# A change to a kernel

A Trainium2 kernel in raw Bass. Each change is traced through the code before it is run; then its result is given, and at the end why.

## The inputs

From the reference program:

~~~python
D_MODEL = 1024
BATCH = 1
SEQ = 512
DEPTH = 2
N_A_LAYERS = DEPTH // 2
N_B_LAYERS = DEPTH - N_A_LAYERS
SSM_EXPAND = 2
D_INNER = SSM_EXPAND * D_MODEL
SSM_HEAD_DIM = 64
SSM_HEADS = D_INNER // SSM_HEAD_DIM
SSM_GROUPS = 4
SSM_STATE = 128
CONV_WIDTH = 4
CHUNK = 256
CONV_DIM = D_INNER + 2 * SSM_GROUPS * SSM_STATE
SSM_IN_DIM = D_INNER + CONV_DIM + SSM_HEADS
MLA_HEADS = 16
QK_NOPE = 64
QK_ROPE = 32
V_HEAD = 64
Q_LORA = 384
KV_LORA = 256
ROPE_BASE = 10000.0
Q_BLOCK = 128
MLA_IN_DIM = Q_LORA + MLA_HEADS * V_HEAD
EPS = 1e-6
DEPTH_2 = 1
CHUNK_2 = 128
A_WIDTH = D_MODEL
A_HEADS = 8
A_HEAD_DIM = A_WIDTH // A_HEADS
B_WIDTH = D_MODEL
B_GROUPS = 16
B_GROUP_DIM = B_WIDTH // B_GROUPS
CONV_WIDTH_2 = 3
D_FF = ((8 * D_MODEL // 3 + 127) // 128) * 128
N_IN = 2 * A_WIDTH + 3 * B_WIDTH + 2 * D_MODEL
_drawn_inputs = setup_inputs
def setup_inputs(seed=0):
    out = dict(first_inputs(seed))
    for name, value in second_inputs(seed + 1).items():
        if name != "x":
            out[name + "_2"] = value
    return out
def setup_inputs(seed=0):
    import zlib
    import numpy as np
    out = dict(_drawn_inputs(seed))
    spreads = {}
    factors = {'g_pre': 3.906,
     'ssm_conv_b': 4.161,
     'ssm_g_out': 6.064,
     'kv_g_in': 8.0,
     'kv_g_latent': 8.0,
     'mla_g_q': 8.0,
     'g_final': 82.313,
     'sgu_norm_2': 100.375,
     'sgu_b_2': 92.041,
     'ffn2_norm_2': 20.116,
     'ssm_D': 2.926,
     'ffn1_norm_2': 8.0,
     'mix_norm_2': 3.879,
     'conv_w_2': 3.138,
     'w_proj_b_2': 3.172}
    for name, (base, spread) in spreads.items():
        noise = np.random.default_rng([zlib.crc32(name.encode()), seed]).standard_normal(out[name].shape)
        drawn = base * np.exp(spread * noise) if base else spread * noise
        out[name] = __import__('jax').numpy.asarray(drawn.astype(out[name].dtype))
    for name, factor in factors.items():
        out[name] = (out[name] * factor).astype(out[name].dtype)
    return out
~~~

## The kernel

This version passes the check below. Parts that the changes do not touch are left out, as marked.

~~~python
from collections import defaultdict
from contextlib import ExitStack
import numpy as np
import concourse.bass as bass
from concourse import mybir
F32 = mybir.dt.float32
F32R = mybir.dt.float32r
BF16 = mybir.dt.bfloat16
I32 = mybir.dt.int32
ACT = mybir.ActivationFunctionType
ALU = mybir.AluOpType
AX = mybir.AxisListType
D = 1024
S = 512
# ... lines 15 to 17 left out
NR = 4
NS = 3
# ... lines 20 to 34 left out
def vec_columns():
    at, out = 0, {}
# ... lines 37 to 56 left out
def unit_order():
    seq = [("ssm_in", 40)]
    seq += [("ssm_in", n) for n in conv_units(0)]
    for units in pair_units():
        seq += [("ssm_in", n) for n in units]
    seq += [("ssm_in", 14), ("ssm_in", 15)]
    seq += [("ssm_out_a", k) for k in range(8)]
    seq += [("ssm_out_b", n) for n in range(8)]
# ... lines 65 to 71 stand in the diff
            seq += [(f + "_in", j), (f + "_in", FT + j)]
        seq += [(f + "_out", 3 * c + n) for c in range(8) for n in range(3)]
        if f == "ffn1":
            seq += [("mix_v", n) for n in range(8)]
            seq += [("mix_in", n) for n in range(8)]
            for j in range(8):
                seq += [("mix_in", 16 + j), ("mix_in", 24 + j), ("mix_in", 8 + j)]
            for j in range(8):
# ... lines 80 to 85 stand in the diff
        nonlocal no
        no += 1
        now = [x for x in due if x[0] <= no]
        side = []
# ... lines 90 to 114 left out
    def unit(n):
# ... lines 116 to 160 left out
class Sem:
# ... lines 162 to 164 left out
    def next(self):
        self.n += 1
        return self.h, self.n
# ... lines 168 to 171 left out
    def up(self):
        self.n += 1
        return self.h
class Waits:
# ... lines 176 to 178 left out
    def wait_ge(self, sem, value):
        if self.met.get(sem.name, 0) < value:
            self.met[sem.name] = value
            self.engine.wait_ge(sem, value)
class Banks:
    def __init__(self):
        self.bank, self.full, self.empty, self.before, self.top = {}, {}, {}, {}, {}
    def place(self, key, bank, full, empty):
        self.bank[key], self.full[key], self.empty[key] = bank, full, empty
        self.before[key] = self.top.get(bank)
        self.top[bank] = key
class Ring:
    def __init__(self, ids):
        self.ids, self.at = ids, 0
    def next(self):
        b = self.ids[self.at % len(self.ids)]
        self.at += 1
        return b
class Squares:
    def __init__(self):
        self.slot, self.square, self.folded, self.gone = {}, {}, {}, {}
        self.n, self.turn, self.last = 0, 0, [None, None]
    def add(self, key):
# ... lines 202 to 214 left out
def build_in(nc, dr, out, top):
    def sem(name):
        return top.enter_context(nc.semaphore(name))
    def sb(name, shape, dt=F32, stack=top):
        return stack.enter_context(nc.sbuf_tensor(name, shape, dt))
    raw = [sb(f"raw{i}", [128, 1024]) for i in range(NR)]
    wr = [sb(f"wr{i}", [128, 1024], F32R) for i in range(NS)]
    wl = [sb(f"wl{i}", [128, 1024], F32R) for i in range(NS)]
# ... lines 223 to 227 left out
    TB = sb("TB", [128, S])
    RS = sb("RS", [128, S])
# ... lines 230 to 238 left out
    PB = [top.enter_context(nc.psum_tensor(f"pb{i}", [128, S], F32)) for i in range(8)]
    ph = ExitStack()
# ... lines 241 to 245 left out
    before = sb("before", [128, 128], F32, ph2)
# ... lines 247 to 263 left out
    ph2.close()
    ph.close()
    CQ = sb("CQ", [128, 2, 3, S], F32R, ph)
# ... lines 267 to 279 stand in the diff
    ph.close()
    HRS, HLS, GAS, UPS = [], [], [], []
    ph = ExitStack()
    HRS.append(sb("ffn1HR", [128, FT, S], F32R, ph))
    HLS.append(sb("ffn1HL", [128, FT, S], F32R, ph))
# ... lines 285 to 308 left out
    def col(name, i=0):
        at = cols[name][0] + i
        return vec[:, at:at + 1]
    s_raw = [sem(f"s_raw{i}") for i in range(NR)]
    s_x = [sem(f"s_x{i}") for i in range(KT)]
    s_vec, s_pos, s_bias, s_ws, s_out = sem("s_vec"), sem("s_pos"), sem("s_bias"), sem("s_ws"), sem("s_out")
    s_hi, s_lo, s_unit = sem("s_hi"), sem("s_lo"), sem("s_unit")
    s_xhi, s_xlo = sem("s_xhi"), sem("s_xlo")
    s_res = sem("s_res")
    s_sq, s_fold, s_sums, s_sv = sem("s_sq"), sem("s_fold"), sem("s_sums"), sem("s_sv")
    s_groot, s_root, s_spread, s_rs, s_vroot = [sem("s_" + n) for n in ("groot", "root", "spread", "rs", "vroot")]
    s_const, s_warm = sem("s_const"), sem("s_warm")
    a_step, v_step, g_step = Chain(sem("s_act_step")), Chain(sem("s_dve_step")), Chain(sem("s_pool_step"))
    s_dtev, s_dtabs, s_dtexp, s_dtrec, s_dtrelu, s_dt = [sem("s_dt" + n) for n in ("ev", "abs", "exp", "rec", "relu", "")]
    s_nega, s_cum, s_prior, s_pv = sem("s_nega"), sem("s_cum"), sem("s_prior"), sem("s_pv")
    s_cm, s_hq, s_chh, s_chl = sem("s_cm"), sem("s_hq"), sem("s_chh"), sem("s_chl")
    s_flip, s_nct = sem("s_flip"), sem("s_nct")
    s_u, s_conv, s_silu = sem("s_u"), sem("s_conv"), sem("s_silu")
    s_mix, s_cb, s_tok, s_xd = sem("s_mix"), sem("s_cb"), sem("s_tok"), sem("s_xd")
    s_dec, s_ll, s_mul, s_y, s_yn = sem("s_dec"), sem("s_ll"), sem("s_mul"), sem("s_y"), sem("s_yn")
    s_zed, s_zsilu, s_zg, s_ynorm = sem("s_zed"), sem("s_zsilu"), sem("s_zg"), sem("s_ynorm")
    s_yhi, s_ylo = sem("s_yhi"), sem("s_ylo")
    s_rotarg, s_sin, s_rot = sem("s_rotarg"), sem("s_sin"), sem("s_rot")
# ... lines 332 to 338 stand in the diff
    s_hn, s_ga, s_gs, s_up, s_hg, s_hhi, s_hlo = [sem("s_" + n) for n in ("hn", "ga", "gs", "up", "hg", "hhi", "hlo")]
    s_vg, s_vsq, s_vgn, s_ug, s_ugg = [sem("s_" + n) for n in ("vg", "vsq", "vgn", "ug", "ugg")]
    s_mt, s_g1, s_gu, s_yahi, s_yalo = [sem("s_" + n) for n in ("mt", "g1", "gu", "yahi", "yalo")]
    s_c1, s_mid, s_cwx, s_ybhi, s_yblo = [sem("s_" + n) for n in ("c1", "mid", "cwx", "ybhi", "yblo")]
    s_e, s_es, s_proj, s_mg, s_mghi, s_mglo = [sem("s_" + n) for n in ("e", "es", "proj", "mg", "mghi", "mglo")]
    s_fin = sem("s_fin")
    seq = unit_order()
    unit = {name: i for i, name in enumerate(seq)}
# ... lines 347 to 358 left out
    def whole(name, n):
        return s_unit, unit[name, n] + 1
# ... lines 361 to 375 left out
    bk = Banks()
    ring, tring, cring = Ring([0, 1, 4, 5, 6, 7]), Ring([2, 3]), Ring([4, 5])
    for what, n, *more in steps:
        if what == "tile":
            if n == 33:
                ring, tring = Ring([0, 1]), Ring([2, 7])
# ... lines 382 to 415 left out
    ring = Ring([0, 1, 2])
# ... lines 417 to 421 left out
    ring = Ring([4, 5, 6, 0, 1])
    for i, n in enumerate(MLA_ORDER):
# ... lines 424 to 432 left out
        if i == 10:
            bk.place("spread cq", 3, (s_spread, spreads["cq"] + 1), (s_tq, 1))
    for hf in range(2):
        for i in range(4):
# ... lines 437 to 449 stand in the diff
            bk.place(("pt", h - 2, 1), 6, (s_turn, 3 * h - 4), (s_pt, 3 * h - 4))
        if h < 16:
            bk.place(("sc", h, 3), 2, (s_sc, 4 * h + 1), (s_exp, 4 * h + 1))
            bk.place(("sc", h, 2), 3, (s_sc, 4 * h + 3), (s_exp, 4 * h + 3))
# ... lines 454 to 461 stand in the diff
    for n in range(8):
        bk.place(("mo", n), ring.next(), whole("mla_out", n), (s_res, 8 + n + 1))
    def place_ffn(f):
        ring = Ring([0, 1, 2, 4, 5, 6, 7])
# ... lines 466 to 490 left out
    ring, mring = Ring([0, 1, 2]), Ring([4, 5, 6, 7])
# ... lines 492 to 496 left out
    ring = Ring([0, 1, 2, 4, 5, 6, 7])
# ... lines 498 to 501 left out
    for j in range(8):
        for p in range(2):
            bk.place(("e", j, p), ring.next(), whole("mix_in", 32 + 8 * p + j), (s_e, 2 * j + p + 1))
            bk.place(("proj", j, p), ring.next(), whole(("proj_a", "proj_b")[p], j), (s_proj, 2 * j + p + 1))
    for n in range(8):
        bk.place(("mx", n), ring.next(), whole("mix_out", n), (s_res, 24 + n + 1))
    place_ffn(1)
    bk.place("sum fin", 3, (s_sums, sums_no["fin"]), (s_sv, taken["fin"]))
# ... lines 510 to 515 stand in the diff
    @block.sync
    def _(e):
        w = Waits(e)
        for j in range(len(seq)):
            name, n = seq[j]
            if j >= NR:
                w.wait_ge(s_lo, j - NR + 1)
            e.dma_start(raw[j % NR][:, 0:width(j)], dr[name][n]).then_inc(s_raw[j % NR], 16)
# ... lines 524 to 526 left out
            if j == unit["ffn1_out", 23] + AHEAD + NR:
                w.wait_ge(*whole("ffn1_out", 23))
# ... lines 529 to 537 left out
    def _(e):
        w = Waits(e)
        n_unit = [0]
        def take(name, n):
            j = unit[name, n]
            assert j == n_unit[0]
            n_unit[0] += 1
            w.wait_ge(s_lo, j + 1)
            return wr[j % NS], wl[j % NS]
        def opened(key):
            old = bk.before[key]
            if old is not None:
                w.wait_ge(*bk.empty[old])
            return PB[bk.bank[key]]
        def three(o, r, l, xr, xl, first, last):
            e.matmul(o, r, xr, start=first, stop=False)
            e.matmul(o, r, xl, start=False, stop=False)
            return e.matmul(o, l, xr, start=False, stop=last)
        def sums(key, at=0, bank=None):
# ... lines 557 to 570 left out
        def tile_of(key, name, n, xr, xl, k=KT, ready=None, side=None):
# ... lines 572 to 580 left out
            m.then_inc(s_unit, 1)
# ... lines 582 to 631 left out
        def first_mixer():
# ... lines 633 to 640 left out
            for k in range(8):
                r, l = take("ssm_out_a", k)
                for t in (2 * k, 2 * k + 1):
# ... lines 644 to 648 left out
                    if t % 2 == 1:
                        m.then_inc(s_unit, 1)
                    for x in tail.get(t, ()):
                        ssm_side(*x)
            for n in range(4):
                o = opened(("ob", n))
                for u in range(2):
# ... lines 656 to 660 left out
                    m.then_inc(s_unit, 1)
        def latents():
            for k in range(4):
# ... lines 664 to 672 left out
                m.then_inc(s_unit, 1)
# ... lines 674 to 687 left out
            for hf in range(2):
                for i in range(4):
# ... lines 690 to 692 left out
                    tk = slice(128 * i, 128 * i + 128)
                    for t in range(2):
                        c = slice(512 * t, 512 * t + 512)
                        e.matmul(o[:, :], CK[:, 0, t, tk], r[:, c], start=t == 0, stop=False)
                        e.matmul(o[:, :], CK[:, 0, t, tk], l[:, c], start=False, stop=False)
# ... lines 698 to 720 stand in the diff
                o = opened(("sc", h, key)) if at == 0 else PB[3]
                n = 128 * (i + 1)
                e.matmul(o[:, at:at + n], q[:, 128 * i:128 * i + 128], kh[:, 0:n], start=True, stop=False)
                e.matmul(o[:, at + n - 128:at + n], identb[:, :], mneg[:, :], start=False, stop=True).then_inc(s_sc, 1)
        def turn(o, h, k, at):
# ... lines 726 to 729 left out
        def turn_most(h):
            w.wait_ge(s_pwd, h + 1)
            w.wait_ge(s_pwa, h + 1)
            turn(opened(("pt", h, 0)), h, 0, 0).then_inc(s_turn, 1)
# ... lines 734 to 736 left out
        def turn_rest(h):
            turn(opened(("pt", h, 2)), h, 2, 0).then_inc(s_turn, 1)
# ... lines 739 to 745 left out
                    m = e.matmul(o[64 * p:64 * p + 64, 128 * k:S], VT[:, k, 64 * h:64 * h + 64],
                                 PT[p][:, TOFF[k]:TOFF[k] + n], start=k == 0, stop=k == 2)
            m.then_inc(s_val, 1)
# ... lines 749 to 756 stand in the diff
                if h < 16:
# ... lines 758 to 765 stand in the diff
                o = opened(("mo", n))
                r, l = take("mla_out", n)
                for t in range(KT):
                    w.wait_ge(s_xlo, tile_x(3, t))
                    c = slice(128 * t, 128 * t + 128)
# ... lines 771 to 773 left out
                m.then_inc(s_unit, 1)
        def ffn(f):
# ... lines 776 to 791 left out
            for c in range(KT):
                o = opened((name, 2, c))
                for n in range(3):
# ... lines 795 to 800 left out
                    m.then_inc(s_unit, 1)
        def second_mixer():
            for hf in range(2):
                for k in range(4):
# ... lines 805 to 818 left out
                    m.then_inc(s_unit, 1)
# ... lines 820 to 855 left out
    def _(e):
        w = Waits(e)
        c = a_step
        n_hi = [0]
# ... lines 860 to 867 stand in the diff
            e.activation(wr[j % NS][:, 0:width(j)], raw[j % NR][:, 0:width(j)], ACT.Copy).then_inc(s_hi, 1)
        def square(key, src, gain=1.0):
            i = sq.slot.get(key)
# ... lines 871 to 902 left out
        def decays(q):
            for h in (2 * q, 2 * q + 1):
                v = LL[q % 2][:, h % 2, :]
                o = PB[bk.bank["decay", h]]
                w.wait_ge(*bk.full["decay", h])
# ... lines 908 to 929 left out
        def first_mixer():
            for what, n, *more in steps:
# ... lines 932 to 947 left out
                elif what == "ysplit":
                    w.wait_ge(*whole("ssm_in", 14))
# ... lines 950 to 971 left out
        def latents():
            for k in range(4):
                hi()
                if k == 3:
                    for i in range(6):
                        w.wait_ge(*whole("kv_down", i // 2))
                        x_hi(i, H[:, i, :], col("g_pre1", i))
            w.wait_ge(*whole("kv_down", 3))
            for t in range(6, KT):
                x_hi(t, H[:, t, :], col("g_pre1", t))
            for i, n in enumerate(MLA_ORDER):
                hi()
                if i == 0:
                    for t in range(2):
# ... lines 986 to 988 left out
                        e.activation(CK[:, 0, t, :], craw[t], ACT.Copy, scale=col("kv_g_latent", t)).then_inc(s_ckhi, 1)
                if n < 3:
# ... lines 991 to 993 left out
                    e.activation(CQ[:, 0, n, :], craw[2 + n], ACT.Copy, scale=col("g_q", n)).then_inc(s_cqhi, 1)
# ... lines 995 to 997 left out
            for hf in range(2):
                hi()
                for i in range(4):
                    w.wait_ge(*bk.full["v", hf, i])
# ... lines 1002 to 1004 left out
        def turned(h, piece, b, c0, c1):
            w.wait_ge(s_turn, 3 * h + piece)
            if h >= 2:
                w.wait_ge(s_val, h // 2)
            e.activation(PT[h % 2][:, c0:c1], PB[b][:, 0:c1 - c0], ACT.Copy).then_inc(s_pt, 1)
        def attention():
            hi()
            for h in range(18):
                if h >= 2:
                    turned(h - 2, 1, 5, 0, 512)
                    turned(h - 2, 2, 6, 512, 1024)
                    turned(h - 2, 3, 5, 1024, 1280)
                if 1 <= h <= 16:
# ... lines 1018 to 1023 left out
                if h < 16:
                    pp, sm = PP[h % 3], st4[h % 3]
                    w.wait_ge(s_low, h + 1)
                    if h >= 3:
                        w.wait_ge(s_turn, 3 * (h - 3) + 3)
                    for i, b, at in ((3, 2, 0), (2, 3, 0), (0, 3, 384), (1, 4, 0)):
                        n = 128 * (i + 1)
                        e.activation(pp[:, POFF[i]:POFF[i] + n], PB[b][:, at:at + n], ACT.Exp, bias=sm[:, 1, i:i + 1],
                                     scale=SCALE, accum_out=sm[:, 2, i:i + 1]).then_inc(s_exp, 1)
                if h < 14 and h % 2 == 0:
                    hi()
                if h >= 2 and h % 2 == 1:
                    j = h // 2 - 1
                    w.wait_ge(s_ot, j + 1)
                    x_hi(j, OT[:, :], None)
            w.wait_ge(s_gain, 1)
            for n in range(8):
                hi()
# ... lines 1042 to 1046 left out
                if n == 7:
                    w.wait_ge(*whole("mla_out", 7))
# ... lines 1049 to 1066 left out
        def second_mixer():
            for hf in range(2):
                for k in range(4):
                    hi()
                for i in range(4):
                    part = VG[:, i, 512 * hf:512 * hf + 512]
                    w.wait_ge(*bk.full["vg", hf, i])
# ... lines 1074 to 1124 left out
    def _(e):
        w = Waits(e)
        c = v_step
        n_lo = [0]
        def lo():
            j = n_lo[0]
# ... lines 1131 to 1136 stand in the diff
        def fold(*key):
            w.wait_ge(s_sq, sq.square[key])
            acc = accs[key[0]]
# ... lines 1140 to 1142 left out
            e.tensor_tensor(acc[:, :], acc[:, :], SQ[i][:, :], ALU.add).then_inc(s_fold, 1)
        def x_lo(st, t, src, gain):
            w.wait_ge(s_xhi, tile_x(st, t))
            r = XR[:, t, :].bitcast(F32)
            if gain is None:
                e.tensor_tensor(XL[:, t, :], src, r, ALU.subtract).then_inc(s_xlo, 1)
            else:
                e.scalar_tensor_tensor(out=XL[:, t, :], in0=src, scalar=gain, in1=r, op0=ALU.mult,
                                       op1=ALU.subtract).then_inc(s_xlo, 1)
        def then(sem_, last):
            return sem_ if last else c.up()
        def newton(dst, done):
            e.tensor_scalar(dst[:, :].bitcast(I32), SV[:, :].bitcast(I32), -0.5, float(0x5F3759DF), ALU.mult,
                            ALU.add).then_inc(c.up(), 1)
# ... lines 1157 to 1167 left out
        def root(key, n=D):
            w.wait_ge(*bk.full["sum " + key])
            e.tensor_scalar(SV[:, :], PB[3][:, 0:4], 1.0 / n, EPS, ALU.mult, ALU.add).then_inc(s_sv, 1)
            w.wait_ge(s_sv, taken[key])
            newton(RN, s_root)
        def row_scale(key):
            b = bk.bank["spread " + key]
            w.wait_ge(*bk.full["spread " + key])
            e.tensor_copy(RS[:, :], PB[b][:, :]).then_inc(s_rs, 1)
        def sum_of(key, n):
            w.wait_ge(*bk.full["sum " + key])
            if key != "g0":
                w.wait_ge(s_groot, rooted[key][1] - 1)
            e.tensor_scalar(GV[:, :], PB[bk.bank["sum " + key]][:, 0:4], 1.0 / n, EPS, ALU.mult, ALU.add).then_inc(s_sv, 1)
        def softplus():
            b = PB[bk.bank["p", 40]]
            w.wait_ge(*bk.full["p", 40])
# ... lines 1185 to 1190 left out
            e.tensor_scalar(DT[:, :], DT[:, :], col("dt_bias"), None, ALU.add).then_inc(c.up(), 1)
# ... lines 1192 to 1195 left out
            e.tensor_scalar(T2[:, :], T1[:, :], 2.0, None, ALU.add).then_inc(c.up(), 1)
            w.wait_ge(c.h, c.n)
            e.reciprocal(T3[:, :], T2[:, :]).then_inc(s_dtrec, 1)
        def gate(what, n):
            if what == "dtsum":
# ... lines 1201 to 1204 left out
                e.tensor_tensor_scan(CM[:, :], T2[:, :], T1[:, :], 0.0, ALU.mult, ALU.add).then_inc(s_cum, 1)
# ... lines 1206 to 1212 left out
        def side(what, *m):
# ... lines 1214 to 1217 left out
            elif what == "prior":
                w.wait_ge(*bk.full["prior"])
                e.tensor_copy(prior[:, :], PB[3][:, 0:1]).then_inc(s_pv, 1)
                w.wait_ge(s_pv, 1)
                e.tensor_scalar(CM[:, :], CM[:, :], prior[:, 0:1], None, ALU.add).then_inc(s_cm, 1)
                w.wait_ge(s_hq, 1)
                e.tensor_tensor(T1[:, :], CM[:, :], HQ[:, :].bitcast(F32), ALU.subtract).then_inc(c.up(), 1)
# ... lines 1225 to 1278 left out
        def residual(stage, n, key, half=False):
# ... lines 1280 to 1325 left out
        def first_mixer():
            for what, n, *more in steps:
# ... lines 1328 to 1341 left out
                elif what == "zed":
                    key = ("p", n)
                    w.wait_ge(*bk.full[key])
                    e.tensor_tensor(SZ[n % 2][:, :], PB[bk.bank[key]][:, :], RS[:, :], ALU.mult).then_inc(s_zed, 1)
# ... lines 1346 to 1355 left out
                elif what == "y":
                    w.wait_ge(*bk.full["y", n])
                    e.scalar_tensor_tensor(out=YN[:, n, :], in0=YN[:, n, :], scalar=col("ssm_D", n), in1=PB[6][:, :],
                                           op0=ALU.mult, op1=ALU.add).then_inc(s_yn, 1)
                elif what == "ysplit":
                    w.wait_ge(*whole("ssm_in", 14))
# ... lines 1362 to 1375 left out
            pieces = rotary()
# ... lines 1377 to 1383 left out
        def latents():
# ... lines 1385 to 1394 left out
            for i, n in enumerate(MLA_ORDER):
                lo()
                if i == 0:
                    row_scale("kv")
                    w.wait_ge(s_rs, 2)
                    w.wait_ge(*whole("kv_down", 3))
                    for t in range(2):
                        e.tensor_tensor(craw[t], PB[t][:, :], RS[:, :], ALU.mult).then_inc(s_craw, 1)
                        w.wait_ge(s_ckhi, t + 1)
                        e.scalar_tensor_tensor(out=CK[:, 1, t, :], in0=craw[t], scalar=col("kv_g_latent", t),
                                               in1=CK[:, 0, t, :].bitcast(F32), op0=ALU.mult,
                                               op1=ALU.subtract).then_inc(s_cklo, 1)
                    fold("ck", 1)
# ... lines 1408 to 1420 stand in the diff
                    w.wait_ge(*bk.full["spread ck"])
                    e.tensor_copy(RK[:, :], PB[7][:, :]).then_inc(s_rk, 1)
                if i == 8:
                    sum_of("cq", 384)
# ... lines 1425 to 1431 stand in the diff
                    e.tensor_tensor(craw[2 + n], o[:, :], RS[:, :], ALU.mult).then_inc(s_craw, 1)
                    w.wait_ge(s_cqhi, n + 1)
                    e.scalar_tensor_tensor(out=CQ[:, 1, n, :], in0=craw[2 + n], scalar=col("g_q", n),
                                           in1=CQ[:, 0, n, :].bitcast(F32), op0=ALU.mult,
                                           op1=ALU.subtract).then_inc(s_cqlo, 1)
                    if n:
                        fold("cq", n)
                else:
# ... lines 1440 to 1472 stand in the diff
                    w.wait_ge(s_exp, 4 * h)
                    e.reciprocal(sm[:, 3, :], sm[:, 2, :]).then_inc(s_tot, 1)
                if h < 16:
# ... lines 1476 to 1478 left out
                    for i, b, at, full in ((3, 2, 0, 1), (2, 3, 0, 3), (0, 3, 384, 3), (1, 4, 0, 4)):
                        n = 128 * (i + 1)
                        w.wait_ge(s_sc, 4 * h + full)
# ... lines 1482 to 1484 left out
                    e.tensor_scalar(sm[:, 1, :], sm[:, 0, :], -SCALE, None, ALU.mult).then_inc(s_low, 1)
                if 1 <= h <= 16:
                    pp, sm = PP[(h - 1) % 3], st4[(h - 1) % 3]
# ... lines 1488 to 1495 stand in the diff
                    w.wait_ge(s_sgs, 8)
                    e.tensor_tensor(OT[:, :], PB[7][:, :], SG[:, j, :], ALU.mult).then_inc(s_ot, 1)
                    x_lo(3, j, OT[:, :], None)
# ... lines 1499 to 1512 left out
        def ffn_side(f, j):
# ... lines 1514 to 1516 left out
            if f == 0 and j == 1:
                w.wait_ge(s_sums, sums_no["m2"])
                e.tensor_scalar(SV[:, :], PB[3][:, 0:4], 1.0 / D, EPS, ALU.mult, ALU.add).then_inc(s_sv, 1)
# ... lines 1520 to 1526 left out
                e.tensor_scalar(SV[:, :], RP[:, :], 1.0 / D, EPS, ALU.mult, ALU.add).then_inc(c.up(), 1)
# ... lines 1528 to 1533 left out
            if f == 0 and READY[0] + 2 <= j < READY[0] + 6:
                w.wait_ge(*bk.full["spread first"])
# ... lines 1536 to 1543 left out
        def ffn(f, gain):
            name = f"ffn{f + 1}"
            for j in range(2 * FT):
                lo()
                ffn_side(f, j)
                for i in ffn_turn(f, j):
# ... lines 1550 to 1552 left out
                    w.wait_ge(*bk.full[name, up, t])
                    w.wait_ge(s_rs, 3 if f == 0 else 5)
                    if not up:
                        e.tensor_tensor(ga, o[:, :], RS[:, :], ALU.mult).then_inc(s_ga, 1)
                        continue
                    e.tensor_tensor(hu, o[:, :], RS[:, :], ALU.mult).then_inc(s_up, 1)
# ... lines 1559 to 1562 left out
                    e.tensor_tensor(HLS[f][:, t, :], hu, HRS[f][:, t, :].bitcast(F32), ALU.subtract).then_inc(s_hlo, 1)
# ... lines 1564 to 1569 left out
        def second_mixer():
# ... lines 1571 to 1580 left out
            e.tensor_tensor(vr[:, :], vs[:, :, 0], vs[:, :, 1], ALU.add).then_inc(c.up(), 1)
            w.wait_ge(c.h, c.n)
            e.tensor_scalar(SV[:, :], vr[:, :], 1.0 / D, EPS, ALU.mult, ALU.add).then_inc(c.up(), 1)
# ... lines 1584 to 1642 left out
            for j in range(8):
# ... lines 1644 to 1657 left out
                e.tensor_tensor(MG[:, 1, j, :], m, MG[:, 0, j, :].bitcast(F32), ALU.subtract).then_inc(s_mglo, 1)
# ... lines 1659 to 1684 left out
        w.wait_ge(*bk.full["spread fin"])
# ... lines 1686 to 1689 left out
    def _(e):
# ... lines 1691 to 1726 left out
        for k in range(5, 0, -1):
            w.wait_ge(c.h, c.n)
            e.tensor_scalar(T3[:, :], T3[:, :], 1.0 / (2 * k + 1), None, ALU.add).then_inc(c.up(), 1)
            mul(T3, T3, T2)
        w.wait_ge(c.h, c.n)
        e.tensor_scalar(T3[:, :], T3[:, :], 1.0, 2.0, ALU.add, ALU.mult).then_inc(c.up(), 1)
# ... lines 1733 to 1735 left out
        e.tensor_tensor(DT[:, :], T3[:, :], DT[:, :], ALU.add).then_inc(s_dt, 1)
        for key, dst in (("g0", GN), ("g1", GN), ("g2", GN), ("g3", GN), ("ck", RT), ("cq", GN)):
# ... lines 1738 to 1740 left out
            e.tensor_scalar(dst[:, :].bitcast(I32), GV[:, :].bitcast(I32), -0.5, float(0x5F3759DF), ALU.mult,
                            ALU.add).then_inc(c.up(), 1)
            for i in range(3):
                w.wait_ge(c.h, c.n)
                e.tensor_tensor(GW[:, :], dst[:, :], dst[:, :], ALU.mult).then_inc(c.up(), 1)
                mul(GW, GW, GV)
                w.wait_ge(c.h, c.n)
# ... lines 1748 to 1753 stand in the diff
    return np.ascontiguousarray(w.transpose(2, 1, 0, 3)).reshape(w.shape[2], 128, k * 128)
def rows_of(w, width):
    k = w.shape[0] // 256
    w = w.reshape(k, 2, 128, w.shape[1] // width, width)
    return np.ascontiguousarray(w.transpose(3, 0, 2, 1, 4)).reshape(-1, 128, 2 * width)
def lay_out(inputs):
# ... lines 1760 to 1766 left out
    f["ssm_out_b"] = np.ascontiguousarray(
        lhs_tiles(w, np.arange(512, 1024)).reshape(4, 128, 2, 1024).transpose(0, 2, 1, 3)).reshape(8, 128, 1024)
    rope = np.arange(256, 288)
    swap = np.concatenate([np.arange(272, 288), np.arange(256, 272)])
    f["kv_down"] = rows_of(z["kv_w_down"][:, np.concatenate([np.arange(256), rope, rope, rope, swap])], 384)
    f["mla_in"] = lhs_tiles(z["mla_w_in"][0], np.arange(1408))
# ... lines 1773 to 1782 stand in the diff
        f[n + "_out"] = lhs_tiles(z[n + "_w_out_2"][0], np.arange(1024))
    w = z["w_in_2"][0]
    f["mix_v"] = rows_of(w[:, 1024:2048], 512)
    f["mix_in"] = lhs_tiles(w, np.concatenate([np.arange(1024), np.arange(2048, 7168)]))
    f["proj_a"] = lhs_tiles(z["w_proj_a_2"][0], np.arange(1024))
# ... lines 1788 to 1836 left out
~~~

## The check

Each version is built for the chip and then run in the instruction-level simulator with its race detector on. The run must end, and the outputs must be finite and agree with the reference within bounds. A version can fail by a data race, a semaphore race, a deadlock, NaN or inf, wrong values, a read of memory that it has not written, or a refusal by the build. The simulator fills memory that was never written with NaN and refuses most reads of bytes that still belong to an earlier tile. The race detector takes semaphore waits and drains, with what follows from them, as order. Queue order serves between TensorE's matmuls and transposes, except in the row-tile case below; on another engine it does not order a compute instruction's write after an earlier compute instruction's read, whatever the distance. It also counts as data races, when nothing orders them, two engines on one PSUM bank and 32-partition quadrant, reads included; two matmuls from different row tiles of one tiling mode into one bank and quadrant; and two Pool instructions in which different Q7 cores both read or both write the same 16 partitions, the cores being counted from each operand's start partition. A wait on an engine's compute instruction covers its earlier compute instructions. Most reads of SBUF or PSUM bytes last written under another tensor's name are refused, padding included.

## Change 1, to the kernel above

~~~diff
--- before.py
+++ after.py
@@ -65,7 +65,8 @@
     seq += [("kv_down", k) for k in range(4)]
     seq += [("mla_in", n) for n in MLA_ORDER]
     seq += [("ukv_v", n) for n in range(2)]
-    seq += [("qk", n) for n in range(8)]
+    for g in range(4):
+        seq += [("qa", g), ("qb", g)]
     seq += [("mla_out", n) for n in range(8)]
     for f in ("ffn1", "ffn2"):
         for j in range(FT):
@@ -80,6 +81,11 @@
                 seq += [("mix_in", 32 + j), ("proj_a", j), ("mix_in", 40 + j), ("proj_b", j)]
             seq += [("mix_out", n) for n in range(8)]
     return seq
+def head_steps():
+    out = [[("q", 0, 0), ("k", 0, 0), ("q", 0, 1)], [("q", 0, 2), ("k", 0, 1)]]
+    for g in (1, 2, 3):
+        out += [[("q", g, 0), ("k", g, 0)], [("q", g, 1)], [("q", g, 2)], [("k", g, 1)]]
+    return out + [[], [], []]
 def ssm_steps():
     steps, due, gates, no = [], [], [], 0
     def tile(n):
@@ -267,13 +273,14 @@
     CK = sb("CK", [128, 2, 2, S], F32R, ph)
     SG = sb("SG", [128, 8, S], F32, ph)
     VT = sb("VT", [128, 4, 1024], F32, ph)
-    QT = [sb(f"QT{i}", [96, S], F32, ph) for i in range(4)]
-    KH = [sb(f"KH{i}", [96, S], F32, ph) for i in range(4)]
+    QT = [sb(f"QT{i}", [128, S], F32, ph) for i in range(5)]
+    KH = [sb(f"KH{i}", [128, S], F32, ph) for i in range(4)]
     PP = [sb(f"PP{i}", [128, 1280], F32, ph) for i in range(3)]
     PT = [sb(f"PT{i}", [128, 1280], F32, ph) for i in range(2)]
     TQ = sb("TQ", [128, S], F32, ph)
     RK = sb("RK", [128, S], F32, ph)
-    Q2 = [sb(f"Q2{i}", [96, S], F32, ph) for i in range(2)]
+    TA = sb("TA", [128, S], F32, ph)
+    TS = sb("TS", [128, S], F32, ph)
     OT = sb("OT", [128, S], F32, ph)
     st4 = [sb(f"st4{i}", [128, 4, 4], F32, ph) for i in range(3)]
     craw = [PP[0][:, 0:512], PP[0][:, 512:1024], PP[1][:, 0:512], PP[1][:, 512:1024], PP[2][:, 0:512]]
@@ -332,7 +339,7 @@
     s_craw, s_kr, s_krope, s_ckhi, s_cklo = [sem("s_" + n) for n in ("craw", "kr", "krope", "ckhi", "cklo")]
     s_cqhi, s_cqlo = sem("s_cqhi"), sem("s_cqlo")
     s_rk, s_tq, s_sg, s_sgs, s_v, s_vt = sem("s_rk"), sem("s_tq"), sem("s_sg"), sem("s_sgs"), sem("s_v"), sem("s_vt")
-    s_qp, s_kp, s_qe, s_qt, s_kh = sem("s_qp"), sem("s_kp"), sem("s_qe"), sem("s_qt"), sem("s_kh")
+    s_qp, s_qe, s_qt, s_kh = sem("s_qp"), sem("s_qe"), sem("s_qt"), sem("s_kh")
     s_sc, s_low, s_exp, s_tot = sem("s_sc"), sem("s_low"), sem("s_exp"), sem("s_tot")
     s_pwd, s_pwa, s_turn, s_pt = sem("s_pwd"), sem("s_pwa"), sem("s_turn"), sem("s_pt")
     s_val, s_ot, s_gain, s_mlo = sem("s_val"), sem("s_ot"), sem("s_gain"), sem("s_mlo")
@@ -437,13 +444,15 @@
             bk.place(("v", hf, i), ring.next(), (s_v, 3 * hf + i + 1) if i < 3 else whole("ukv_v", hf),
                      (s_vt, 4 * hf + i + 1))
     ring = Ring([0, 1])
-    def place_project(pr, p):
-        h = 2 * pr + p
-        bk.place(("q", h), ring.next(), (s_qp, pr + 1) if p == 0 else whole("qk", pr), (s_qe, h + 1))
-        if p == 0:
-            bk.place(("k", pr), ring.next(), (s_kp, pr + 1), (s_kh, 2 * pr + 2))
-    place_project(0, 0)
-    place_project(0, 1)
+    pieces = head_steps()
+    def place_project(h):
+        for kind, g, i in pieces[h + 1]:
+            if kind == "q":
+                bk.place(("q", g, i), ring.next(), (s_qp, 3 * g + i + 1), (s_qe, 2 * g + i + 1) if i < 2 else
+                         (s_qt, 4 * g + 4))
+            else:
+                bk.place(("k", g, i), ring.next(), whole(("qa", "qb")[i], g), (s_kh, 4 * g + 2 * i + 2))
+    place_project(-1)
     for h in range(18):
         if h >= 2:
             bk.place(("pt", h - 2, 0), 5, (s_turn, 3 * h - 5), (s_pt, 3 * h - 5))
@@ -454,8 +463,8 @@
             bk.place(("sc", h, 1), 4, (s_sc, 4 * h + 4), (s_exp, 4 * h + 4))
         if h >= 2:
             bk.place(("pt", h - 2, 2), 5, (s_turn, 3 * h - 3), (s_pt, 3 * h - 3))
-        if h < 14:
-            place_project(h // 2 + 1, h % 2)
+        if h < 16:
+            place_project(h)
         if h >= 3 and h % 2 == 1:
             bk.place(("o", h // 2 - 1), 7, (s_val, h // 2), (s_ot, h // 2))
     ring = Ring([0, 1, 2, 4, 5, 6])
@@ -510,6 +519,8 @@
     bk.place("spread fin", 3, (s_spread, spreads["fin"] + 1), (s_fin, 8))
     def ffn_turn(f, j):
         return () if j < READY[f] else range(j + 1) if j == READY[f] else (j,)
+    def queries(h):
+        return QT[h % 4 if h % 4 < 3 else 3 + h // 4 % 2]
     def width(j):
         return dr[seq[j][0]][seq[j][1]].shape[1]
     block = top.enter_context(nc.Block())
@@ -698,23 +709,28 @@
                         m = e.matmul(o[:, :], CK[:, 1, t, tk], r[:, c], start=False, stop=t == 1)
                     m.then_inc(s_v if i < 3 else s_unit, 1)
         half = [None, None]
-        def project(pr, p):
-            if p == 0:
-                half[:] = take("qk", pr)
-            r, l = half
-            o = opened(("q", 2 * pr + p))
-            for t in range(3):
-                c = slice(384 * p + 128 * t, 384 * p + 128 * t + 128)
-                m = three(o[:, :], r[:, c], l[:, c], CQ[:, 0, t, :], CQ[:, 1, t, :], t == 0, t == 2)
-            m.then_inc(s_unit if p == 1 else s_qp, 1)
-            if p == 0:
-                o = opened(("k", pr))
-                for t in range(2):
-                    c = slice(768 + 128 * t, 896 + 128 * t)
-                    m = three(o[:, :], r[:, c], l[:, c], CK[:, 0, t, :], CK[:, 1, t, :], t == 0, t == 1)
-                m.then_inc(s_kp, 1)
+        def project(h):
+            for kind, g, i in pieces[h + 1]:
+                if kind == "q":
+                    if i < 2:
+                        half[:] = take(("qa", "qb")[i], g)
+                    r, l = half
+                    o = opened(("q", g, i))
+                    at = 384 if i == 2 else 0
+                    for t in range(3):
+                        c = slice(at + 128 * t, at + 128 * t + 128)
+                        m = three(o[:, :], r[:, c], l[:, c], CQ[:, 0, t, :], CQ[:, 1, t, :], t == 0, t == 2)
+                    m.then_inc(s_qp, 1)
+                else:
+                    r, l = half
+                    o = opened(("k", g, i))
+                    at = (384, 768)[i]
+                    for t in range(2):
+                        c = slice(at + 128 * t, at + 128 * t + 128)
+                        m = three(o[:, :], r[:, c], l[:, c], CK[:, 0, t, :], CK[:, 1, t, :], t == 0, t == 1)
+                    m.then_inc(s_unit, 1)
         def scores(h):
-            q, kh = QT[h % 4], KH[h % 4]
+            q, kh = queries(h), KH[h % 4]
             w.wait_ge(s_qt, h + 1)
             w.wait_ge(s_kh, h + 1)
             for i, key, at in ((3, 3, 0), (2, 2, 0), (0, 2, 384), (1, 1, 0)):
@@ -749,8 +765,7 @@
         def attention():
             w.wait_ge(s_cqlo, 3)
             w.wait_ge(s_vt, 8)
-            project(0, 0)
-            project(0, 1)
+            project(-1)
             for h in range(18):
                 if h >= 2:
                     turn_most(h - 2)
@@ -758,8 +773,8 @@
                     scores(h)
                 if h >= 2:
                     turn_rest(h - 2)
-                if h < 14:
-                    project(h // 2 + 1, h % 2)
+                if h < 16:
+                    project(h)
                 if h >= 3 and h % 2 == 1:
                     values(h // 2 - 1)
             for n in range(8):
@@ -860,8 +875,9 @@
         def hi():
             j = n_hi[0]
             n_hi[0] += 1
-            if j >= len(seq):
+            if j >= len(seq) or seq[j][0] in ("qa", "qb"):
                 return
+            w.wait_ge(s_hi, j)
             w.wait_ge(s_raw[j % NR], 16 * (j // NR + 1))
             if j >= NS:
                 w.wait_ge(s_unit, j - NS + 1)
@@ -1131,6 +1147,13 @@
             n_lo[0] += 1
             if j >= len(seq):
                 return
+            if seq[j][0] in ("qa", "qb"):
+                w.wait_ge(s_hi, j)
+                w.wait_ge(s_raw[j % NR], 16 * (j // NR + 1))
+                w.wait_ge(s_unit, j - NS + 1)
+                e.tensor_copy(wr[j % NS][:, 0:width(j)], raw[j % NR][:, 0:width(j)]).then_inc(s_hi, 1)
+                return
+            w.wait_ge(s_lo, j)
             w.wait_ge(s_hi, j + 1)
             e.tensor_tensor(wl[j % NS][:, 0:width(j)], raw[j % NR][:, 0:width(j)],
                             wr[j % NS][:, 0:width(j)].bitcast(F32), ALU.subtract).then_inc(s_lo, 1)
@@ -1408,13 +1431,21 @@
                     w.wait_ge(s_rot, 1)
                     e.tensor_tensor(TQ[64:128, :], TB[64:128, :], RS[64:128, :], ALU.mult).then_inc(c.up(), 1)
                     w.wait_ge(c.h, c.n)
+                    e.tensor_copy(TA[64:96, :], TB[96:128, :])
+                    e.tensor_copy(TA[96:128, :], TB[64:96, :]).then_inc(c.up(), 1)
+                    w.wait_ge(c.h, c.n)
+                    e.tensor_tensor(TS[64:128, :], TA[64:128, :], RS[64:128, :], ALU.mult)
                     e.tensor_tensor(KH[0][64:96, :], PB[2][64:96, :], TQ[64:96, :], ALU.mult)
-                    e.tensor_tensor(Q2[0][64:96, :], PB[2][96:128, :], TQ[96:128, :], ALU.mult).then_inc(s_kr, 1)
+                    e.tensor_tensor(OT[64:96, :], PB[2][96:128, :], TQ[96:128, :], ALU.mult).then_inc(c.up(), 1)
+                    w.wait_ge(c.h, c.n)
+                    e.tensor_tensor(KH[0][96:128, :], PB[2][64:96, :], TS[64:96, :], ALU.mult)
+                    e.tensor_tensor(OT[96:128, :], PB[2][96:128, :], TS[96:128, :], ALU.mult).then_inc(s_kr, 1)
                     w.wait_ge(s_kr, 1)
-                    e.tensor_tensor(KH[0][64:96, :], KH[0][64:96, :], Q2[0][64:96, :], ALU.add).then_inc(c.up(), 1)
+                    e.tensor_tensor(KH[0][64:96, :], KH[0][64:96, :], OT[64:96, :], ALU.add)
+                    e.tensor_tensor(KH[0][96:128, :], KH[0][96:128, :], OT[96:128, :], ALU.subtract).then_inc(c.up(), 1)
                     w.wait_ge(c.h, c.n)
                     for k in range(1, 4):
-                        e.tensor_copy(KH[k][64:96, :], KH[0][64:96, :]).then_inc(s_krope, 1)
+                        e.tensor_copy(KH[k][64:128, :], KH[0][64:128, :]).then_inc(s_krope, 1)
                 if i == 2:
                     sum_of("ck", 256)
                 if i == 4:
@@ -1425,7 +1456,9 @@
                 if i == 10:
                     w.wait_ge(*bk.full["spread cq"])
                     w.wait_ge(s_krope, 3)
-                    e.tensor_tensor(TQ[:, :], PB[3][:, :], TB[:, :], ALU.mult).then_inc(s_tq, 1)
+                    e.tensor_tensor(TQ[:, :], PB[3][:, :], TB[:, :], ALU.mult)
+                    e.tensor_tensor(TA[64:128, :], PB[3][64:128, :], TA[64:128, :], ALU.mult)
+                    e.tensor_copy(TS[96:128, :], PB[3][96:128, :]).then_inc(s_tq, 1)
                 o = PB[bk.bank["mi", n]]
                 w.wait_ge(*bk.full["mi", n])
                 if n < 3:
@@ -1440,33 +1473,39 @@
                     e.tensor_tensor(SG[:, n - 3, :], o[:, :], RS[:, :], ALU.mult).then_inc(s_sg, 1)
             for hf in range(2):
                 lo()
-        def project(pr, p):
-            if p == 0:
-                lo()
-            h = 2 * pr + p
-            o = PB[bk.bank["q", h]]
-            qt = QT[h % 4]
-            w.wait_ge(*bk.full["q", h])
-            w.wait_ge(s_tq, 1)
-            e.tensor_tensor(Q2[p][64:96, :], o[96:128, :], TQ[96:128, :], ALU.mult)
-            if h >= 4:
-                w.wait_ge(s_sc, 4 * (h - 4) + 4)
-            e.tensor_tensor(qt[:, :], o[0:96, :], TQ[0:96, :], ALU.mult).then_inc(s_qe, 1)
-            w.wait_ge(s_qe, h + 1)
-            e.tensor_tensor(qt[64:96, :], qt[64:96, :], Q2[p][64:96, :], ALU.add).then_inc(s_qt, 1)
-            if p == 0:
-                o = PB[bk.bank["k", pr]]
-                w.wait_ge(*bk.full["k", pr])
-                w.wait_ge(s_rk, 1)
-                for i in range(2):
-                    h = 2 * pr + i
-                    if h >= 4:
-                        w.wait_ge(s_sc, 4 * (h - 4) + 4)
-                    e.tensor_tensor(KH[h % 4][0:64, :], o[64 * i:64 * i + 64, :], RK[64 * i:64 * i + 64, :],
-                                    ALU.mult).then_inc(s_kh, 1)
+        def project(h):
+            for kind, g, i in pieces[h + 1]:
+                if kind == "q":
+                    if i < 2:
+                        lo()
+                    o = PB[bk.bank["q", g, i]]
+                    qt, last = QT[i], QT[3 + g % 2]
+                    w.wait_ge(*bk.full["q", g, i])
+                    w.wait_ge(s_tq, 1)
+                    if g:
+                        w.wait_ge(s_sc, 4 * (4 * g - 4 + i) + 4)
+                    if g >= 2:
+                        w.wait_ge(s_sc, 4 * (4 * g - 5) + 4)
+                    e.tensor_tensor(qt[0:96, :], o[0:96, :], TQ[0:96, :], ALU.mult)
+                    e.tensor_tensor(qt[96:128, :], o[64:96, :], TA[64:96, :], ALU.mult).then_inc(s_qt, 1)
+                    if i < 2:
+                        e.tensor_tensor(last[32 * i:32 * i + 32, :], o[96:128, :], TS[96:128, :],
+                                        ALU.mult).then_inc(s_qe, 1)
+                    else:
+                        e.tensor_tensor(last[64:96, :], o[96:128, :], TA[96:128, :], ALU.mult)
+                        e.tensor_tensor(last[96:128, :], o[96:128, :], TQ[96:128, :], ALU.mult).then_inc(s_qt, 1)
+                else:
+                    o = PB[bk.bank["k", g, i]]
+                    w.wait_ge(*bk.full["k", g, i])
+                    w.wait_ge(s_rk, 1)
+                    for p in range(2):
+                        h = 4 * g + 2 * i + p
+                        if h >= 4:
+                            w.wait_ge(s_sc, 4 * (h - 4) + 4)
+                        e.tensor_tensor(KH[h % 4][0:64, :], o[64 * p:64 * p + 64, :], RK[64 * p:64 * p + 64, :],
+                                        ALU.mult).then_inc(s_kh, 1)
         def attention():
-            project(0, 0)
-            project(0, 1)
+            project(-1)
             for h in range(18):
                 if 1 <= h <= 16:
                     sm = st4[(h - 1) % 3]
@@ -1488,8 +1527,8 @@
                     p = pp[:, POFF[3]:POFF[3] + 512]
                     w.wait_ge(s_tot, h)
                     e.tensor_scalar(p, p, sm[:, 3, 3:4], None, ALU.mult).then_inc(s_pwd, 1)
-                if h < 14:
-                    project(h // 2 + 1, h % 2)
+                if h < 16:
+                    project(h)
                 if h >= 2 and h % 2 == 1:
                     j = h // 2 - 1
                     w.wait_ge(*bk.full["o", j])
@@ -1748,6 +1787,11 @@
                 e.tensor_scalar(GW[:, :], GW[:, :], -0.5, 1.5, ALU.mult, ALU.add).then_inc(c.up(), 1)
                 w.wait_ge(c.h, c.n)
                 e.tensor_tensor(dst[:, :], dst[:, :], GW[:, :], ALU.mult).then_inc(s_groot if i == 2 else c.up(), 1)
+        for j in range(unit["qa", 0], unit["qb", 3] + 1):
+            w.wait_ge(s_lo, j)
+            w.wait_ge(s_hi, j + 1)
+            e.tensor_tensor(wl[j % NS][:, 0:width(j)], raw[j % NR][:, 0:width(j)],
+                            wr[j % NS][:, 0:width(j)].bitcast(F32), ALU.subtract).then_inc(s_lo, 1)
 def lhs_tiles(w, cols):
     k = w.shape[0] // 128
     w = w[:, cols].reshape(k, 128, -1, 128)
@@ -1773,10 +1817,15 @@
     up = z["kv_w_up"].reshape(256, 16, 128)
     f["ukv_v"] = rows_of(np.ascontiguousarray(up[:, :, 64:]).reshape(256, 1024), 512)
     base = np.arange(16)[:, None] * 96
-    qc = np.concatenate([base + np.arange(96), base + np.arange(80, 96), base + np.arange(64, 80)], 1).reshape(-1)
-    q = lhs_tiles(z["mla_w_uq"][0], qc).reshape(8, 2, 128, 384).transpose(0, 2, 1, 3).reshape(8, 128, 768)
-    k = lhs_tiles(np.ascontiguousarray(up[:, :, 0:64]).reshape(256, 1024), np.arange(1024))
-    f["qk"] = np.concatenate([q, k], 2)
+    at = []
+    for g in range(4):
+        last = base[4 * g + 3] + np.arange(96)
+        for i in range(3):
+            at += [base[4 * g + i] + np.arange(96), last[32 * i:32 * i + 32]]
+    q = lhs_tiles(z["mla_w_uq"][0], np.concatenate(at)).reshape(4, 3, 128, 384)
+    k = lhs_tiles(np.ascontiguousarray(up[:, :, 0:64]).reshape(256, 1024), np.arange(1024)).reshape(4, 2, 128, 256)
+    f["qa"] = np.concatenate([q[:, 0], k[:, 0]], 2)
+    f["qb"] = np.concatenate([q[:, 1], q[:, 2], k[:, 1]], 2)
     f["mla_out"] = lhs_tiles(z["mla_w_out"][0], np.arange(1024))
     for n in ("ffn1", "ffn2"):
         f[n + "_in"] = lhs_tiles(z[n + "_w_in_2"][0], np.arange(44 * 128))
~~~

### Trace

1. The hunks in order.
- `unit_order`: eight `qk` units become `qa`,`qb` per group g, still eight.
- `head_steps`: twelve q pieces and eight k pieces over 17 slots.
- SBUF: `QT` five and `KH` four at 128 partitions; `Q2` gone; `TA`, `TS` new.
- Semaphores: `s_kp` gone.
- `place_project`: banks 0/1, full on `s_qp`/`s_unit`, empty on `s_qe`/`s_qt`/`s_kh`.
- Placement loop: `h < 16`.
- `queries(h)`: maps a head to `QT`.
- PE `project`, `scores`, `attention`.
- ACT `hi`: skips `qa`/`qb`, gains `wait_ge(s_hi, j)`.
- DVE `lo`: does the hi copy for `qa`/`qb`, gains `wait_ge(s_lo, j)`.
- DVE rope block: `TA`, `TS`, `OT`, `KH`.
- DVE `i == 10`: `TQ`, `TA`, `TS` from `PB[3]`.
- DVE `project`, `attention`.
- Pool: lo subtract for `qa`/`qb`.
- Host layout of `qa` (640 wide), `qb` (1024 wide).

2. Unit chain. Let a = `unit["qa", 0]`. Two engines now increment `s_hi` and two increment `s_lo`. Can a wait be met by different increments? DVE waits `s_hi >= j` before making it j+1; ACT at a+8 waits `s_hi >= a+8`. Pool waits `s_lo >= j`; DVE at a+8 waits `s_lo >= a+8`. Both counters are one serial chain. Pool's overwrite of `wl[j % 3]` follows `s_hi >= j+1`, which follows DVE's `s_unit >= j-2`. The DMA reuse of `raw` waits on `s_lo`, which follows the copy. Call counts: ACT calls `hi()` once plus at h = 0,2,..,12, eight calls, as before; DVE calls `lo()` for i < 2 in four groups, eight calls. DVE's `lo()` runs ahead by an offset that is in lines left out; the call count is unchanged.

3. PE pieces. `pieces[h+1]`: h=-1 gives q00, k00, q01; h=0 gives q02, k01; h=1 gives q10, k10; h=2 q11; h=3 q12; h=4 k11; the last is k31 at h=12. `half` holds `qa` for q·0 and k·0 (columns 0:384, 384:640), `qb` for q·1, q·2, k·1 (0:384, 384:768, 768:1024); these match `lay_out`. `s_unit` rises once per unit on the k piece, its last reader. `s_qp` reaches 3g+i+1 as placed. Does `scores(h)` precede its producer? Head 2 and 3 need q02, k01 from h=0; head 4 needs q10, k10 from h=1; head 7 needs q12 (h=3), k11 (h=4). All are issued earlier. DVE at h=1 waits `s_sc >= 4` (head 0), at h=3 `s_sc >= 12` (head 2), at h=4 for heads 6, 7 `s_sc >= 12, 16`; each is issued before on PE. No cycle in the printed lines.

4. Counters. `s_qt` per group: one each for i=0,1, two for i=2, so heads 4g..4g+3 get 4g+1..4g+4, and `scores` waits h+1. Head 4g+3 waits on the last write to `last`, which covers the earlier DVE writes to rows 0:64. Bank release: i<2 by `s_qe` = 2g+i+1 on the last reader of `o`, i=2 by `s_qt` = 4g+4, k by `s_kh` = 4g+2i+2. `QT[3 + g % 2]` is rewritten at g=2 after `s_sc >= 16` (head 3), at g=3 after 32 (head 7); `queries(3)`=QT3, `queries(7)`=QT4 agree. These hold.

5. Rope block, `TA` and `TS`. `TA[64:128]` is written from `TB` with a chain wait before `TS[64:128] = TA * RS`; both SBUF inputs start at partition 64. `TS` is first read by `KH[0][96:128] = PB[2][64:96] * TS[64:96]`, after the `c.up()` on the later `OT[64:96]` write, which covers it. Products with `PB[2]` take one PSUM input. The add and subtract pair equal start partitions (64/64, 96/96). `OT[64:128]` is written before it is read, under `s_kr`. `KH[0][64:128]` is fully written before the three copies. At `i == 10`, `TQ`, `TA`, `TS` are overwritten after `s_krope >= 3`, which covers all earlier DVE readers; `s_tq` sits on the last of the three `PB[3]` reads. `OT` in attention is rewritten after waits on `s_qt`-dependent PE results, so its order follows.

6. Arithmetic. Take TQ rows 64:96 = r·[cos;cos], 96:128 = r·[-s;+s], from the old sum x·TQ[64:96] + swap(x)·TQ[96:128]; TA holds them exchanged. New q is [x·C ; x·S]. New k rows 64:96 are K = k·C + swap(k)·S; rows 96:128 are k·S − swap(k)·C. Old product: x·C·K + swap(x)·S·K = x·C·K + x·swap(S)·swap(K), with swap(S) = −S and swap(K) = swap(k)·C − k·S. So the second term is x·S·(k·S − swap(k)·C), which is the new rows. For `last`: rows 0:64 use `TS[96:128]` = r; rows 64:96 use `TA[96:128]` = r·C; rows 96:128 use `TQ[96:128]` = r·S. All three agree, given `PB[3]` equal on all partitions as the old use requires.

7. Space. A 96-partition tensor reserves its bytes on all partitions, so `QT` +2 KiB, `TA`+`TS` replace two `Q2`: net 2 KiB. The total cannot be formed from the printed lines.

8. New names over old bytes. `ph.close()` releases the first mixer's tensors and these are allocated over them. `TA[0:64]` and `TS[0:64]` are never read. `QT`, `KH` rows 0:128 are written before `scores`. Who orders the first write to `TA`/`TS` after the first mixer's accesses of those bytes? The block waits on `s_rs >= 2`, `whole("kv_down", 3)` and `s_rot`; which old tensor lies below is left out. The first two of these waits stand before the writes of `craw`, all three before those of `TQ` and `KH[0]`.

9. `TB` reads: new copies come after `s_rot >= 1` and after the `TQ` product that already read `TB[64:128]`. Ordered.

10. Look-ahead of `lo`. ACT calls `hi()` once at the top of `attention` and then, in the loop over h, only at even h < 14; in `latents` each `hi()` precedes the waits on the tile of the same trip, and both engines make eight calls; a shared offset is likely. If `lo()` runs one unit ahead, the DVE calls map: last `latents` call → qa0, q00 → qb0, q01 → qa1, q10 (h=1) → qb1, q11 (h=2) → qa2, ..., q30 → qb3, q31 (h=10) → `mla_out` 0 with waits `s_lo >= a+8`, `s_hi >= a+9`. The call at q11 (j=a+4) waits `s_unit >= a+2` (k01, h=0): met. The call at q31 needs ACT's hi of a+8. ACT's eight calls then cover a+1..a+8, the last at h=12, after its `exp` of head 12, which waits `s_low >= 13`. DVE makes `s_low` 13 in its trip h=12, but it is stopped in trip h=10 at `w.wait_ge(s_hi, j + 1)`. That is a cycle. With offset two, q30 (h=9) needs a+8 while ACT issues it at h=10 after `s_low >= 11`: also a cycle. With offset zero there is none: all eight calls fall on `qa`/`qb`, and `mla_out` 0 is handled in the loop after attention. The priming calls are left out; nothing printed fixes the offset. The three new empty slots, the skip in `hi` and the Pool range fit offset zero, where q00's `lo()` precedes `bk.full["q",0,0]` as required, and the call at q31 (j=a+7) waits `s_unit >= a+5` (k20, h=5).

11. Weighing. No printed line gives a certain fault; the only failure found, the deadlock of step 10, needs an unseen offset. The riskiest new access is Pool's write of `wl[j % NS]` against PE's earlier reads, closed by `w.wait_ge(s_hi, j + 1)` through DVE's `s_unit` wait. The forecast is a pass, with deadlock next and lack of space after it.

Verdict before the run: it passes the check (chance of passing: 60 in 100).

### Result

The version deadlocked.

~~~text
DeadlockException: Deadlock detected!
simulate(): machine quiescent with 19 timeline(s) still parked — deadlock:
  core 0 I-10690: parked on SemWait { wait: SyncWait { sync_type: semaphore, id: 200, ant_name: Some("s_ot"), wait_mode: sem_ge_imm, wait_value: Some(4), wait_reg: None }, receive_overhead_ns: 8 }
  core 0 I-13531: parked on SemWait { wait: SyncWait { sync_type: semaphore, id: 117, ant_name: Some("s_hi"), wait_mode: sem_ge_imm, wait_value: Some(83), wait_reg: None }, receive_overhead_ns: 7 }
  core 0 I-15729: parked on SemWait { wait: SyncWait { sync_type: semaphore, id: 96, ant_name: Some("barrier_Pool_Activation_PE_DVE_SP_gather"), wait_mode: sem_ge_imm, wait_value: Some(4), wait_reg: None }, receive_overhead_ns: 8 }
[cut]
~~~

## Trying a fix

Step 10 found this cycle, in its offset-two case. DVE's `lo()` at q30, h = 9, waits `s_hi` >= 83 for `mla_out` 0; ACT waits `s_ot` >= 4 in trip 9, before its h = 10 `hi()`. The repair advances ACT's calls by one, keeping eight.

~~~diff
--- before.py
+++ after.py
@@ -1026,4 +1026,5 @@
         def attention():
             hi()
+            hi()
             for h in range(18):
                 if h >= 2:
@@ -1047,5 +1048,5 @@
                         e.activation(pp[:, POFF[i]:POFF[i] + n], PB[b][:, at:at + n], ACT.Exp, bias=sm[:, 1, i:i + 1],
                                      scale=SCALE, accum_out=sm[:, 2, i:i + 1]).then_inc(s_exp, 1)
-                if h < 14 and h % 2 == 0:
+                if h < 12 and h % 2 == 0:
                     hi()
                 if h >= 2 and h % 2 == 1:
~~~

ACT now copies `mla_out` 0 at h = 8 and `mla_out` 1 at h = 10. Their `s_unit` waits need k21 from PE's h = 8 and k30 from its h = 9; neither needs later ACT work. DVE's calls at h = 9 and 10 are then met. The skipped calls cost no wait. What remains is a likely equal offset on ACT, in left-out lines, and a race or wrong value that the deadlock hid. Chance of passing: 82 in 100.

The patched version passed the check.

The run confirms that the order of ScalarE's calls was the fault; step 10's offset of two agrees with the pass. An equal offset on ScalarE was a likely reading of left-out lines. The patch cures the cycle and keeps the change whole; the patched version was not run on a chip. ScalarE now waits for k21 at the end of trip 8; trip 9, ahead of the `s_ot` wait, was another place.

## Why change 1 failed

The rule comes from the code: each engine stops at its wait, so `hi(j)` must not stand behind a wait on DVE work that follows `lo(j)`. In the original kernel both engines' seventh calls fell in trip 10, so neither stood a trip ahead of the other. A chip would likely hang too: the Trainium skill, "Debugging Trainium Hangs", names unsatisfiable semaphore waits as a cause (not run).

The trace in hindsight. Step 10 found the cycle for offsets one and two, then dismissed it: "nothing printed fixes the offset", and the empty slots, the skip and the Pool range "fit offset zero". Those three fit other offsets as well, so zero was assumed without a check.

The printed code argued against it. The guard `if j >= len(seq)` in `hi` and `lo` serves calls that run past the last unit. A look-ahead was therefore likely, and both nonzero offsets traced ended in deadlock.

Step 2 compared only totals ("the call count is unchanged"), not the trips in which the calls fall. Step 3's "No cycle in the printed lines" left out ScalarE. The lack of space ranked in step 11 did not occur, in the failing version or in the patched version.

To carry over. When a change moves one engine's prefetch calls to other loop trips, list call by call the unit and the trip on each engine that shares the counter, look-ahead included; equal totals do not suffice. A guard against running past the end of the sequence points to a nonzero look-ahead.
